# A change to a kernel

A Trainium2 kernel in raw Bass. Each change is traced through the code before it is run; then its result is given, and at the end why.

## The inputs

From the reference program:

~~~python
D_MODEL = 1024
BATCH = 1
SEQ = 256
DEPTH = 1
EPS = 1e-6
GRID_W = 64
D_MIX = D_MODEL
GLA_HEADS = 4
GLA_DK = 64
GLA_DV = 128
GLA_KEY_WIDTH = GLA_HEADS * GLA_DK
GLA_WIDTH = GLA_HEADS * GLA_DV
GLA_GATE_RANK = 16
GLA_GATE_NORM = 16.0
GLA_CHUNK = 64
ATT_HEADS = 8
ATT_KV_HEADS = 2
ATT_HEAD_DIM = 64
ATT_WIDTH = ATT_HEADS * ATT_HEAD_DIM
ATT_KV_WIDTH = ATT_KV_HEADS * ATT_HEAD_DIM
Q_BLOCK = 128
ROPE_THETA = 10000.0
N_GROUPS = 8
EXPERTS_PER_GROUP = 8
N_EXPERTS = N_GROUPS * EXPERTS_PER_GROUP
TOP_K = 2
D_EXPERT = 512
MOE_BLOCK = 128
IN_SIZES = (GLA_KEY_WIDTH, GLA_KEY_WIDTH, GLA_WIDTH, GLA_WIDTH,
            GLA_GATE_RANK, GLA_GATE_RANK,
            ATT_WIDTH, ATT_KV_WIDTH, ATT_KV_WIDTH)
D_IN = 2336
N_MEM = 256
NORM_EPS = 1e-6
NEG_INF = -1e30
MIX_WIDTH = D_MODEL
MOBA_WIDTH = MIX_WIDTH // 2
RET_WIDTH = MIX_WIDTH - MOBA_WIDTH
MOBA_HEAD_DIM = 64
MOBA_HEADS = MOBA_WIDTH // MOBA_HEAD_DIM
MOBA_BLOCK = 256
MOBA_TOPK = 3
MOBA_Q_BLOCK = 32
def setup_inputs(seed=0):
    out = dict(first_inputs(seed))
    for name, value in second_inputs(seed + 1).items():
        if name != "x":
            out[name + "_2"] = value
    return out
def setup_inputs(seed=0):
    import zlib
    import numpy as np
    out = dict(_drawn_inputs(seed))
    spreads = {}
    factors = {'gla_up_fwd_bias': 2.936,
     'gla_out_gain': 3.78,
     'q_norm_gain': 2.859,
     'k_norm_gain': 2.768,
     'b_group': 4.863,
     'b_expert': 5.897,
     'att_out_gain': 4.025,
     'norm2_gain': 2.816}
    for name, (base, spread) in spreads.items():
        noise = np.random.default_rng([zlib.crc32(name.encode()), seed]).standard_normal(out[name].shape)
        drawn = base * np.exp(spread * noise) if base else spread * noise
        out[name] = __import__('jax').numpy.asarray(drawn.astype(out[name].dtype))
    for name, factor in factors.items():
        out[name] = (out[name] * factor).astype(out[name].dtype)
    return out
~~~

## The kernel

This version passes the check below. Parts that the changes do not touch are left out, as marked.

~~~python
from contextlib import ExitStack
import numpy as np
import concourse.bass as bass
from concourse import mybir
F32 = mybir.dt.float32
I32 = mybir.dt.int32
ALU = mybir.AluOpType
ACT = mybir.ActivationFunctionType
AX = mybir.AxisListType
P = 128
SEQ, D = 256, 1024
TT = SEQ // P
KD = D // P
EPS = 1e-6
GLA_H, GLA_DK, GLA_DV, GLA_CHUNK, GLA_RANK = 4, 64, 128, 64, 16
GATE_NORM = 16.0
GQA_H, GQA_KV, HD = 8, 2, 64
NG, EPG, NE, F_EXP = 8, 8, 64, 512
D_IN = 2336
# ... lines 20 to 32 left out
NB = NE // BATCH
MAX_ROUNDS = SEQ // TOK
NEG = -1e30
# ... lines 36 to 40 left out
MOE_UNITS = [(part, q) for q in range(BATCH) for part in ("gate", "up", "down")]
assert len(MOE_UNITS) == 2 * RING
def shape_constants():
# ... lines 44 to 52 left out
    cols = {
        "ident": np.eye(P, dtype=f),
        "neghalf": np.full((P, 32), -0.5),
        "cum_f": np.concatenate([fwd.astype(f) - ref_f, fwd], 1),
        "cum_b": np.concatenate([bwd.astype(f) - ref_b, bwd], 1),
        "rest_f": same & (s > t),
        "rest_b": same & (s < t),
# ... lines 60 to 66 stand in the diff
    pos = np.arange(SEQ)
    inv = (f(10000.0) ** (-np.arange(0, 32, 2, dtype=f) / f(32))).astype(f)
    ang = np.concatenate([(pos // 64).astype(f)[:, None] * inv, (pos % 64).astype(f)[:, None] * inv], -1).astype(f)
    cos, sin = np.cos(ang).astype(f), np.sin(ang).astype(f)
    by_tile = lambda a: a.reshape(TT, P, -1).transpose(1, 0, 2).reshape(P, -1)
    cols["gqa_cos"] = by_tile(np.repeat(cos, 2, axis=1))
    cols["gqa_sin"] = by_tile(sin)
    cols["gqa_nsin"] = by_tile(-sin)
    at, n = {}, 0
    for name, a in cols.items():
        at[name] = (n, n + a.shape[1])
        n += a.shape[1]
    c1 = np.concatenate([np.asarray(a, f) for a in cols.values()], 1)
# ... lines 80 to 99 left out
    mask = np.concatenate([fwd, fwd, bwd, bwd], 1).astype(np.int32)
    return c1, at, c2, at2, mask
def build(nc, t_in, consts, out):
    c1_at, c2_at = consts["c1_at"], consts["c2_at"]
    with ExitStack() as ctx:
# ... lines 105 to 128 left out
        def S(name):
            name = counted.get(name, (name,))[0]
            if name not in sems:
                sems[name] = ctx.enter_context(nc.semaphore(name))
            return sems[name]
        def at(name, value):
            _, base, stride = counted.get(name, (name, 0, 1))
            return S(name), base + stride * value
# ... lines 137 to 139 left out
        xT_ = sb("xT", KD * SEQ)
        xT = xT_.rearrange("p (k s) -> p k s", k=KD)
        mix_ = sb("mix", TT * D)
        mix = mix_.rearrange("p (t d) -> p t d", t=TT)
        big = sb("big", 6144)
        aux = sb("aux", 7680)
        c1 = sb("c1", consts["c1"].shape[1])
        c2 = sb("c2", KD * SEQ)
        gla_mask = sb("gla_mask", 4 * P, I32)
        row_gain = sb("row_gain", 2 * D).rearrange("p (r d) -> p r d", r=2)
        col_gain = sb("col_gain", 6 * KD).rearrange("p (r k) -> p r k", r=6)
# ... lines 151 to 153 left out
        def C1(name, lo=0, hi=None):
            a, b = c1_at[name]
            return c1[:, a + lo:(b if hi is None else a + hi)]
        def C2(name, lo=0, hi=None):
            a, b = c2_at[name]
            return c2[:, a + lo:(b if hi is None else a + hi)]
        ident = C1("ident")
        bank = [ctx.enter_context(nc.psum_tensor(f"bank{i}", [P, 512], F32)) for i in range(8)]
# ... lines 162 to 171 left out
        gain_rows = aux[0:6 * KD, 4096:4096 + P]
# ... lines 173 to 181 left out
        small = big[:, TT * D_IN:6144]
# ... lines 183 to 185 left out
        gla_gain = sb("gla_gain", GLA_DV)[:, :]
        qk_gain = small[:, 768:896]
        att_gain = small[:, 896:1408]
# ... lines 189 to 199 left out
        def cut(n):
            cut_at[0] += n
            return big[:, cut_at[0] - n:cut_at[0]]
# ... lines 203 to 209 stand in the diff
        gate_of = cut(2 * NE).rearrange("p (t e) -> p t e", t=TT)
        place = cut(2 * NE).rearrange("p (t e) -> p t e", t=TT)
        slots_now = cut(TOK)
        rounds_f = cut(8)
        sel = cut(2 * P).rearrange("p (t s) -> p t s", t=TT)
        sel_gate = cut(2 * P).rearrange("p (t s) -> p t s", t=TT)
        sel_gateT = cut(2 * P)
        xg = cut(KD * P).rearrange("p (k s) -> p k s", k=KD)
        eg = cut(2 * P).rearrange("p (i c) -> p i c", i=2)
        hx = cut(2 * P).rearrange("p (i j f) -> p i j f", i=2, j=4)
# ... lines 220 to 281 left out
        def _(sp):
            for t in range(TT):
                sp.dma_start(x[:, t, :], x_rows[:, t, :]).then_inc(S(f"x_in{t}"), 16)
            for g, (c, n) in enumerate(IN_UNITS):
                src = chunks(t_in["w_in"][0])[:, :, c:c + n]
                dst = slot(g)[:, 0:KD * n].rearrange("p (k c) -> p k c", k=KD)
                if g == 0:
                    sp.dma_start(dst[:, 0:4, :], src[:, 0:4, :]).then_inc(S("w1_first"), 16)
                    sp.dma_start(dst[:, 4:8, :], src[:, 4:8, :]).then_inc(S("w1_in0"), 16)
                else:
                    sp.dma_start(dst, src).then_inc(S(f"w1_in{g}"), 16)
# ... lines 293 to 297 left out
            def moe_load(u, expert):
                part, _ = MOE_UNITS[u]
# ... lines 300 to 332 left out
            for u, (src, view, signal, value) in enumerate(post):
                if u < RING:
                    part, q = MOE_UNITS[u + RING]
                    sp.wait_ge(S("moe_d" if part == "down" else "moe_gu"), rounds * NE + (q + 2 - BATCH))
                else:
                    sp.wait_ge(*at(post[u - RING][2], post[u - RING][3]))
                dst = view(slot(G2 + u))
                if isinstance(src, tuple):
                    for w in range(2):
                        sp.dma_start(dst[:, :, w, :], src[w]).then_inc(S(f"w2_in{u % RING}"), 16)
                else:
                    h = src.shape[1] // 2
                    sp.dma_start(dst[:, 0:h, :], src[:, 0:h, :]).then_inc(S(f"w2_in{u % RING}"), 16)
                    sp.dma_start(dst[:, h:, :], src[:, h:, :]).then_inc(S(f"w2_in{u % RING}"), 16)
# ... lines 347 to 351 left out
        def _(pool):
            def load(dst, src, name):
                pool.dma_start(dst, src).then_inc(S(name), 16)
# ... lines 355 to 358 left out
            W = GLA_H * GLA_DK
            load(gate_up[0:16, 0:W], t_in["gla_up_fwd"][0], "gateup_in")
# ... lines 361 to 371 stand in the diff
            def rstd(name, n, width, col, ready):
                pool.wait_ge(*at(f"{name}_ss", ready))
                pool.tensor_scalar(stat[:, col:col + n], stat[:, col:col + n], 1.0 / width, EPS, ALU.mult,
                                   ALU.add).then_inc(S("pool_chain"), 1)
                pool_chain[0] += 1
                pool.wait_ge(*at("pool_chain", pool_chain[0]))
                pool.tensor_tensor(stat[:, col:col + n], stat[:, col:col + n], C1("neghalf", 0, n),
# ... lines 379 to 381 left out
                rstd_tile("n1", t, 0)
# ... lines 383 to 388 stand in the diff
                pool.wait_ge(*at("mm_rstd", t + 1))
# ... lines 390 to 393 left out
            load(row_gain[:, 1, :], t_in["final_gain"].rearrange("(o d) -> o d", o=1).to_broadcast([P, D]), "finalgain_in")
            rstd_tile("att", 0, 2, 512)
            for t in range(TT):
                rstd("gla", GLA_H, GLA_DV, 8 + GLA_H * t, t + 1)
# ... lines 398 to 427 left out
        def _(pe):
            def transposes(name, src, t, b0=None):
                if b0 is None:
                    pe.wait_ge(*at(f"{name}_n", t + 1))
                    b0 = 4 + 2 * t
                for k in range(KD):
                    i = pe.transpose(bank[b0 + k // 4][:, (k % 4) * P:(k % 4 + 1) * P],
                                     src[:, t, k * P:(k + 1) * P], ident)
                i.then_inc(S(f"{name}_tp"), 1)
            def wait_T(name, t):
                pe.wait_ge(*at(f"{name}_Ta", t + 1))
                pe.wait_ge(*at(f"{name}_Tv", t + 1))
# ... lines 440 to 451 left out
            def linear_T(name, g, rhsT, j0=0, tiles=slice(0, SEQ)):
                w = slot(g).rearrange("p (k c) -> p k c", k=KD)
                lo, hi = tiles.start, tiles.stop
# ... lines 455 to 500 left out
            def in_products():
# ... lines 502 to 515 stand in the diff
                                i.then_inc(S("in_mm"), 1)
                            yield
            def key_products():
# ... lines 519 to 521 left out
                for j in range(4):
# ... lines 523 to 525 left out
                    if j >= 2:
                        pe.wait_ge(*at("ck_ev", j - 1))
# ... lines 528 to 537 left out
            def project(n):
                for _ in range(n):
                    next(in_steps)
            def keys(n):
                for _ in range(n):
                    next(key_steps)
            pe.wait_ge(*at("c1_in", 16))
            for t in range(TT):
# ... lines 546 to 564 stand in the diff
                          stop=True).then_inc(S("gate_mm"), 1)
            project(12)
            def decay_sums(i4):
# ... lines 568 to 570 left out
                for t in range(TT):
                    i = pe.matmul(bank[6 + i4 % 2][:, t * SEQ:(t + 1) * SEQ],
                                  la[:, t, di * SEQ + r * P:di * SEQ + (r + 1) * P],
                                  C1("cum_f" if di == 0 else "cum_b"), start=True, stop=True)
                i.then_inc(S("sum_mm"), 1)
            pe.wait_ge(*at("c1_rest", 16))
# ... lines 577 to 590 left out
            for t in range(TT):
                pe.wait_ge(*at(f"in_ev{t}", 3))
# ... lines 593 to 628 left out
            def gqa_values(n):
                pe.wait_ge(*at("gqa_PT", n + 1))
                if n == 4:
                    pe.wait_ge(*at("att_o", 1))
# ... lines 633 to 651 left out
            def gla_chunk_kv(di):
                pe.wait_ge(*at("key_rest", di + 1))
                if di == 0:
                    pe.wait_ge(*at("gla_masked", GLA_H))
                    for t in range(TT):
                        pe.wait_ge(*at(f"in_ev{t}", 4))
# ... lines 658 to 669 left out
            def gla_out(t):
# ... lines 671 to 673 left out
                for h in range(GLA_H):
                    r, o = h // 2, 64 * (h % 2)
                    b = bank[6 + h % 2]
                    dst = b[:, r * P:(r + 1) * P]
# ... lines 678 to 691 left out
            for n in range(10):
# ... lines 693 to 707 left out
                    gla_chunk_kv(n - 4)
                if n in (6, 7):
# ... lines 710 to 723 stand in the diff
            wait_T("mix", 1)
            product("out", xT, 0, 1, slot(OUT_G[0]).rearrange("p (k c) -> p k c", k=KD))
# ... lines 726 to 728 left out
            keys(4)
# ... lines 730 to 733 left out
            for t in range(TT):
# ... lines 735 to 739 left out
                if t == 0:
                    keys(4)
            keys(12)
            pe.wait_ge(*at("picked", 1))
            pe.matmul(bank[3][:, 0:NE], C1("before"), picked[:, 0, :], start=True, stop=True)
            pe.matmul(bank[3][:, NE:2 * NE], C1("before"), picked[:, 1, :], start=True, stop=False)
            pe.matmul(bank[3][:, NE:2 * NE], C1("ones"), picked[:, 0, :], start=False, stop=True)
# ... lines 747 to 754 stand in the diff
            with pe.Fori(0, rounds) as c, pe.Fori(0, NB) as b:
                it = c * NB + b
                def arrive(part, q):
                    u = MOE_UNITS.index((part, q))
                    pe.wait_ge(*at(f"moe_in{u % RING}", it * 32 + 16 * (u // RING + 1)))
# ... lines 760 to 769 left out
                    i.then_inc(S("moe_gu"), 1)
                def down(q):
# ... lines 772 to 777 stand in the diff
                    for k in range(4):
                        for m in range(4):
                            i = pe.matmul(bank[6 + q % 2][TOK * m:TOK * (m + 1), 0:SEQ],
                                          hT[:, q % 2, TOK * k:TOK * (k + 1)], w[:, k, SEQ * m:SEQ * (m + 1)],
# ... lines 782 to 790 stand in the diff
                        i = pe.matmul(bank[2 + k // 4][:, (k % 4) * P:(k % 4 + 1) * P], xn[:, t, k * P:(k + 1) * P],
# ... lines 792 to 797 stand in the diff
                    hidden_pair(q)
                    down(q)
                pe.wait_ge(*at("moe_selT", it + 1))
                pe.wait_ge(*at("moe_y_a", it * BATCH + BATCH))
                pe.wait_ge(*at("moe_y_v", it * BATCH + BATCH))
                for half in range(2):
                    for t in range(TT):
                        n = 2 * half + t
                        if n >= 2:
                            pe.wait_ge(*at("moe_xadd", it * 4 + n))
# ... lines 808 to 932 left out
        def _(act):
            A = nc.scalar.activation
            act_chain = [0]
            def link(i):
                i.then_inc(S("act_chain"), 1)
                act_chain[0] += 1
                act.wait_ge(*at("act_chain", act_chain[0]))
# ... lines 940 to 946 left out
            def evac_T(name, gain=None, dst=xT, tiles=range(TT), b0=(4, 6)):
                for t in tiles:
                    act.wait_ge(*at(f"{name}_tp", t + 1))
                    src = bank[b0[t]]
                    if gain is None:
                        i = A(dst[:, 0:4, t * P:(t + 1) * P], src[:, :].rearrange("p (k s) -> p k s", k=4), ACT.Copy)
                    else:
                        for k in range(4):
                            i = A(dst[:, k, t * P:(t + 1) * P], src[:, k * P:(k + 1) * P], ACT.Copy,
                                  scale=col_gain[:, gain, k:k + 1])
                    i.then_inc(S(f"{name}_Ta"), 1)
            def softmax(name, units, pr, key_tiles, score_banks, tile0_out=None):
                heads, NSB, NPR = units // TT, len(score_banks), pr.shape[1]
                for n in range(units):
# ... lines 961 to 965 left out
                    w = key_tiles(n // heads) * P
# ... lines 967 to 981 stand in the diff
                act.wait_ge(*at("in_mm", 2 * u + 1))
                A(proj[:, 0, c:c + n], bank[0][:, 0:n], ACT.Copy, scale=stat[:, 0:1]).then_inc(S("in_ev0"), 1)
# ... lines 984 to 989 stand in the diff
                link(A(gate_tmp[:, 0, t, :], bank[6 + t][:, :], ACT.Abs))
            for t in range(TT):
                i = A(gate_tmp[:, 1, t, :], gate_tmp[:, 0, t, :], ACT.Exp, scale=-1.0)
# ... lines 993 to 995 left out
            for t in range(TT):
                A(gqa_tmp[:, t, :, :].rearrange("p h d -> p (h d)"), proj[:, t, C_AQ:C_AV], ACT.Square
                  ).then_inc(S("gqa_sq"), 1)
            for t in range(TT):
                A(gate_tmp[:, 0, t, :], gate_tmp[:, 1, t, :], ACT.Ln, bias=1.0).then_inc(S("gate_ln"), 1)
# ... lines 1001 to 1027 left out
            def gla_copies(t):
                act.wait_ge(*at("gla_o", t + 1))
                for odd in range(2):
                    src = bank[6 + odd][:, 0:2 * P].rearrange("p (r d) -> p r d", r=2)
                    for dst, f, name in ((o_gla[:, t, :], ACT.Copy, "gla_oc"), (gate_tmp[:, 1, t, :], ACT.Square, "gla_sq")):
                        A(dst.rearrange("p (r o d) -> p r o d", r=2, o=2)[:, :, odd, :], src, f).then_inc(S(name), 1)
            def att_squares(t):
                act.wait_ge(*at("att_o", t + 1))
                square("att", o_att, 2, mem_junk[:, :, 0:512], t)
# ... lines 1037 to 1040 left out
            in_evac(4)
            gqa_exp(6)
# ... lines 1043 to 1059 stand in the diff
                square("n2", x, 4, mix, t)
                evac_T("n2", 5, tiles=(t,), b0=(4, 4))
                act.wait_ge(*at("n2_rstd", t + 1))
                A(xn[:, t, :].rearrange("p (k q) -> p q k", k=KD), x[:, t, :].rearrange("p (q k) -> p q k", k=KD), ACT.Copy,
                  scale=stat[:, 4 + t:5 + t]).then_inc(S("n2_n"), 1)
            act.wait_ge(*at("route_d", 1))
            A(rg[1], rg[0], ACT.Exp).then_inc(S("route_e"), 1)
            act.wait_ge(*at("route_d", 2))
            A(rs[6], rs[5], ACT.Exp).then_inc(S("route_e"), 1)
            for j in range(2, 4):
                keys(j)
            act.wait_ge(*at("moegain_in", 16))
            act.wait_ge(*at("rounds_ready", 1))
# ... lines 1073 to 1084 stand in the diff
                    act.wait_ge(*at("moe_d", it * BATCH + q + 1))
                    for m in range(2):
                        i = A(y_batch[TOK * q:TOK * (q + 1), SEQ * m:SEQ * (m + 1)],
                              bank[6 + q % 2][TOK * m:TOK * (m + 1), 0:SEQ], ACT.Copy)
                    i.then_inc(S("moe_y_a"), 1)
            squares("fin", x, 6, mix, lambda t: act.wait_ge(*at("moe_x", 1)))
            def evac_even(name, n, dst_of, bank_of, scale=1.0):
                for u in range(n):
                    act.wait_ge(*at(f"{name}_mm", 2 * u + 1))
                    A(dst_of(u), bank_of(u), ACT.Copy, scale=scale).then_inc(S(f"{name}_ev0"), 1)
            def two_chunks(dst, j):
                return dst[:, 2 * j:2 * j + 2, :].rearrange("p k s -> p (k s)")
            squares("pm", x, 38, mix, lambda t: act.wait_ge(*at("x_final", t + 1)))
# ... lines 1098 to 1101 left out
            A(two_chunks(r_qT, 0), bank[0][:, :], ACT.Copy).then_inc(S("r_T"), 1)
            act.wait_ge(*at("in2_mm", 11))
            A(proj2[:, 0, IN2_UNITS[5]:IN2_UNITS[5] + 512], bank[2][:, :], ACT.Copy).then_inc(S("in2_ev0"), 1)
            for r in range(2):
# ... lines 1106 to 1108 left out
                A(two_chunks(m_qT, r), bank[4 + r][:, :], ACT.Copy, scale=HD ** -0.5).then_inc(S("m_T"), 1)
# ... lines 1110 to 1112 left out
            A(ret_g, proj2[:, :, C_RG:C_RG + 512], ACT.Silu).then_inc(S("rg_silu"), 1)
            act.wait_ge(*at("ret_o", TT))
            for t in range(TT):
                A(r_square[:, t, :], bank[t][:, :], ACT.Square).then_inc(S("ret_sq"), 1)
            for t in range(TT):
                A(ret_o[:, t, :], bank[t][:, :], ACT.Copy).then_inc(S("ret_oc"), 1)
            softmax("moba", 16, m_probs, lambda t: t + 1, (2, 3, 0, 1))
            evac_T("mix2")
            def y_half(name, t):
                for u in range(2):
                    act.wait_ge(*at(f"{name}_mm", 2 * t + u + 1))
                    A(y[:, t, 512 * u:512 * (u + 1)], bank_y(name, u, t)[:, :], ACT.Copy).then_inc(S(f"{name}_ev{t}"), 1)
# ... lines 1125 to 1141 left out
            for j in range(KF):
# ... lines 1143 to 1145 left out
                A(ff_e[:, j % 4, :], bank[j % 4][:, 0:SEQ], ACT.Silu).then_inc(S("ff_silu"), 1)
# ... lines 1147 to 1150 left out
        def _(dve):
            V = nc.vector
            dve_chain = [0]
            def link(i):
                i.then_inc(S("dve_chain"), 1)
                dve_chain[0] += 1
                dve.wait_ge(*at("dve_chain", dve_chain[0]))
# ... lines 1158 to 1166 left out
            def evac_T(name, gain=None, dst=xT, tiles=range(TT), b0=(4, 6)):
                for t in tiles:
                    dve.wait_ge(*at(f"{name}_tp", t + 1))
                    src = bank[b0[t] + 1]
                    if gain is None:
                        i = V.tensor_copy(dst[:, 4:8, t * P:(t + 1) * P], src[:, :].rearrange("p (k s) -> p k s", k=4))
                    else:
                        i = V.tensor_tensor(dst[:, 4:8, t * P:(t + 1) * P], src[:, :].rearrange("p (k s) -> p k s", k=4),
                                            col_gain[:, gain, 4:8].unsqueeze(2).to_broadcast([P, 4, P]), ALU.mult)
                    i.then_inc(S(f"{name}_Tv"), 1)
# ... lines 1177 to 1191 left out
                output(1)
            def plain_max(name, score_banks):
# ... lines 1194 to 1200 stand in the diff
            def in_evac(u):
                c, n = IN_UNITS[u]
                dve.wait_ge(*at("in_mm", 2 * u + 2))
                V.tensor_scalar(proj[:, 1, c:c + n], bank[1][:, 0:n], stat[:, 1:2], None, ALU.mult
                                ).then_inc(S("in_ev1"), 1)
            in_evac(0)
# ... lines 1207 to 1212 stand in the diff
            qk = proj[:, :, C_AQ:C_AV].rearrange("p t (h d) -> p t h d", d=HD)
            dve.wait_ge(*at("gqa_sq", TT))
            V.tensor_reduce(stat[:, 16:16 + TT * NH].rearrange("p (t h) -> p t h", t=TT), gqa_tmp, AX.X, ALU.add
                            ).then_inc(S("gqa_ss"), 1)
            dve.wait_ge(*at("qkgain_in", 32))
            for a, b, g in ((0, GQA_H, 0), (GQA_H, NH, HD)):
                gain = qk_gain[:, g:g + HD].unsqueeze(1).unsqueeze(1).to_broadcast([P, TT, b - a, HD])
# ... lines 1220 to 1225 left out
            dve.wait_ge(*at("c1_rest", 16))
# ... lines 1227 to 1254 left out
            def gla_mask_scores(h):
                dve.wait_ge(*at("gla_sc", h + 1))
                V.copy_predicated(scores[:, h, :], gla_mask[:, :], bank[6 + h % 2][:, :]).then_inc(S("gla_masked"), 1)
# ... lines 1258 to 1272 left out
            def gqa_max(n):
                t, h = n // 4, GQA_PAIRS[n % 4][0]
                dve.wait_ge(*at("gqa_sc", n + 1))
                V.tensor_reduce(negmax[:, 8 * t + h:8 * t + h + 3:2], bank[2 + n % 2][:, :].rearrange("p (j s) -> p j s", j=2),
                                AX.X, ALU.max, negate=True).then_inc(S("gqa_nm"), 1)
# ... lines 1278 to 1282 left out
            def gqa_output(t):
                dve.wait_ge(*at("gqa_pv", 4 * (t + 1)))
                link(V.reciprocal(ersum[:, 8 * t:8 * t + 8], esum[:, 8 * t:8 * t + 8]))
                V.tensor_tensor(o_att[:, t, :].rearrange("p (h d) -> p h d", d=HD),
                                bank[5][:, :].rearrange("p (h d) -> p h d", d=HD),
                                ersum[:, 8 * t:8 * t + 8].unsqueeze(2).to_broadcast([P, 8, HD]), ALU.mult
                                ).then_inc(S("att_o"), 1)
            def gla_squares_sum(t):
                dve.wait_ge(*at("gla_sq", 2 * (t + 1)))
                V.tensor_reduce(stat[:, 8 + 4 * t:12 + 4 * t], gate_tmp[:, 1, t, :].rearrange("p (h d) -> p h d", h=GLA_H),
                                AX.X, ALU.add).then_inc(S("gla_ss"), 1)
# ... lines 1294 to 1298 left out
            def mix_tile(t):
                dve.wait_ge(*at("att_rstd", t + 1))
                V.scalar_tensor_tensor(mix[:, t, 512:1024], o_att[:, t, :], stat[:, 2 + t:3 + t], att_gain, ALU.mult, ALU.mult)
                dve.wait_ge(*at("gg_silu", t + 1))
                V.tensor_tensor(mix[:, t, 0:512], o_gla[:, t, :], gla_sg[:, t, :], ALU.mult).then_inc(S("mix_n"), 1)
# ... lines 1304 to 1318 left out
            dve.wait_ge(*at("mask_in", 16))
# ... lines 1320 to 1332 left out
            gqa_output(0)
# ... lines 1334 to 1338 left out
            dve.wait_ge(*at("glagain_in", 16))
            gla_squares_sum(0)
# ... lines 1341 to 1353 stand in the diff
                V.tensor_tensor(xs, xs, bank[(2 * u + t) % 4][:, :], ALU.add).then_inc(S(f"{name}_ev{t}"), 1)
            add_out("out", 0, 0)
            add_out("out", 0, 1)
            add_out("out", 1, 0)
            evac_T("n2", 5, tiles=(0,), b0=(4, 4))
            add_out("out", 1, 1)
            evac_T("n2", 5, tiles=(1,), b0=(4, 4))
            for t in range(TT):
                dve.wait_ge(*at("route_mm", t + 1))
                dve.wait_ge(*at("n2_rstd", t + 1))
                i = V.scalar_tensor_tensor(logits[:, t, :], bank[t][:, 0:72], stat[:, 4 + t:5 + t], b_route, ALU.mult, ALU.add)
# ... lines 1365 to 1371 stand in the diff
                link(V.tensor_reduce(top, src, AX.X, ALU.max))
                link(V.tensor_tensor(tmp, src, over(top, n), ALU.is_equal))
                link(V.tensor_tensor(tmp, tmp, rank, ALU.mult))
                link(V.tensor_reduce(rs[11], tmp, AX.X, ALU.max))
# ... lines 1376 to 1389 stand in the diff
            link(V.reciprocal(rs[4], rs[3]))
            dve.wait_ge(*at("route_e", 2))
            link(V.tensor_scalar(rs[7], rs[6], 1.0, None, ALU.add))
# ... lines 1393 to 1409 stand in the diff
            V.memset(stat[:, 123:124], 0.0).then_inc(S("moe_d"), 1)
# ... lines 1411 to 1437 stand in the diff
                    for q in range(BATCH):
                        dve.wait_ge(*at("moe_e", it * BATCH + q + 1))
# ... lines 1440 to 1443 left out
                        dve.wait_ge(*at("moe_h", it * BATCH + q + 1))
                        V.transpose(hT[:, q % 2, :], hx[:, q % 2, :, :].rearrange("p j f -> p (j f)")
                                    ).then_inc(S("moe_hT"), 1)
                        dve.wait_ge(*at("moe_d", it * BATCH + q + 1))
# ... lines 1448 to 1451 left out
                    for n in range(4):
                        half, t = n // 2, n % 2
# ... lines 1454 to 1460 stand in the diff
            V.memset(stat[:, 121:122], 0.0).then_inc(S("moe_x"), 1)
# ... lines 1462 to 1485 left out
            for c0, nh, hw, name in ((C_MQ, 2 * MOBA_H, 8, "moba"), (C_RQ, 2 * RET_H, 32, "ret")):
                v = proj2[:, :, c0:c0 + nh * HD].rearrange("p t (h d) -> p t h d", d=HD)
                lo, hi = v[:, :, :, 0:hw], v[:, :, :, hw:2 * hw]
# ... lines 1489 to 1497 left out
                V.tensor_tensor(hi, tmp[2], tmp[3], ALU.add).then_inc(S("rope"), 1)
# ... lines 1499 to 1511 left out
            V.tensor_reduce(stat[:, 40:48], r_square[:, :, :].rearrange("p t (h d) -> p (t h) d", h=RET_H), AX.X,
                            ALU.add).then_inc(S("ret_ss"), 1)
# ... lines 1514 to 1541 left out
            def add_normed(of, col, row, signal, t):
# ... lines 1543 to 1545 left out
                V.tensor_tensor(x[:, t, :], x[:, t, :], y[:, t, :], ALU.add).then_inc(S(signal), 1)
# ... lines 1547 to 1582 left out
def kernel(**inputs):
# ... lines 1584 to 1586 left out
    arrays, t_in = {}, {}
# ... lines 1588 to 1591 left out
        t_in[name] = dram(f"in_{name}_dram", np.ascontiguousarray(inputs[name]))
    c1, c1_at, c2, c2_at, mask = shape_constants()
    consts = {"c1": dram("const_1", c1), "c2": dram("const_2", c2), "mask": dram("const_mask", mask),
# ... lines 1595 to 1599 left out
~~~

## The check

Each version is built for the chip and then run in the instruction-level simulator with its race detector on. The run must end, and the outputs must be finite and agree with the reference within bounds. A version can fail by a data race, a semaphore race, a deadlock, NaN or inf, wrong values, a read of memory that it has not written, or a refusal by the build. The simulator fills memory that was never written with NaN and refuses most reads of bytes that still belong to an earlier tile.

## Change 1, to the kernel above

~~~diff
--- before.py
+++ after.py
@@ -60,7 +60,6 @@
         "before": s < t,
         "ones": np.ones((P, P)),
         "rank8": np.tile(NG - np.arange(NG), (P, 1)),
-        "rank64": np.tile(NE - np.arange(NE), (P, 1)),
         "slot": np.tile(np.arange(TOK), (P, 1)),
         "rounds": np.tile(TOK * np.arange(1, MAX_ROUNDS), (P, 1)),
     }
@@ -203,7 +202,8 @@
         w_route = aux[:, 6144:6144 + KD * 72].rearrange("p (k e) -> p k e", k=KD)
         b_route = aux[:, 6720:6792]
         logits = cut(2 * 72).rearrange("p (t e) -> p t e", t=TT)
-        rt = [cut(128).rearrange("p (t e) -> p t e", t=TT) for _ in range(5)]
+        rt = [cut(128).rearrange("p (t e) -> p t e", t=TT) for _ in range(3)]
+        r8 = [cut(16).rearrange("p (t e) -> p t e", t=TT) for _ in range(6)]
         rg = [cut(16).rearrange("p (t e) -> p t e", t=TT) for _ in range(4)]
         rs = [cut(TT) for _ in range(12)]
         picked = cut(2 * NE).rearrange("p (t e) -> p t e", t=TT)
@@ -361,11 +361,8 @@
             load(gate_up[16:32, W:2 * W], t_in["gla_up_bwd"][0], "gateup_in")
             load(gate_up[32:33, 0:W], t_in["gla_up_fwd_bias"], "gateup_in")
             load(gate_up[32:33, W:2 * W], t_in["gla_up_bwd_bias"], "gateup_in")
-            load(gla_mask[:, :], consts["mask"], "mask_in")
-            load(gla_gain, t_in["gla_out_gain"][0:1, :].to_broadcast([P, GLA_DV]), "glagain_in")
             load(qk_gain[:, 0:HD], t_in["q_norm_gain"][0:1, :].to_broadcast([P, HD]), "qkgain_in")
             load(qk_gain[:, HD:], t_in["k_norm_gain"][0:1, :].to_broadcast([P, HD]), "qkgain_in")
-            load(att_gain, t_in["att_out_gain"][0:1, :].to_broadcast([P, 512]), "attgain_in")
             pool_chain = [0]
             def rstd_tile(name, t, col, width=D):
                 rstd(name, 1, width, col + t, t + 1)
@@ -383,6 +380,9 @@
             pool.wait_ge(*at("w1_in0", 16))
             for t in range(TT):
                 load(mem[:, t, :], mem_rows[:, t, :], f"mem_in{t}")
+            load(gla_mask[:, :], consts["mask"], "mask_in")
+            load(gla_gain, t_in["gla_out_gain"][0:1, :].to_broadcast([P, GLA_DV]), "glagain_in")
+            load(att_gain, t_in["att_out_gain"][0:1, :].to_broadcast([P, 512]), "attgain_in")
             load(moe_gain, t_in["norm2_gain"][0].rearrange("(p k) -> p k", p=P), "moegain_in")
             for t in range(TT):
                 rstd_tile("mm", t, 36)
@@ -502,14 +502,14 @@
                 for u, (c, n) in enumerate(IN_UNITS):
                     w = slot(u)[:, 0:KD * n].rearrange("p (k c) -> p k c", k=KD)
                     pe.wait_ge(*at("w1_first" if u == 0 else f"w1_in{u}", 16))
-                    for t in range(TT):
-                        if u == 0:
+                    for lo, t in (((0, 0), (0, 1), (4, 0), (4, 1)) if u == 0 else ((0, 0), (0, 1))):
+                        if u > 0:
+                            pe.wait_ge(*at(f"in_ev{t}", u))
+                        elif lo == 0:
                             wait_T("n1", t)
-                        else:
-                            pe.wait_ge(*at(f"in_ev{t}", u))
-                        for k in range(KD):
-                            if (u, t, k) == (0, 0, 4):
-                                pe.wait_ge(*at("w1_in0", 16))
+                        elif t == 0:
+                            pe.wait_ge(*at("w1_in0", 16))
+                        for k in range(lo, lo + 4 if u == 0 else KD):
                             i = pe.matmul(bank[t][:, 0:n], xT[:, k, t * P:(t + 1) * P], w[:, k, :], start=(k == 0),
                                           stop=(k == KD - 1))
                             if k == KD - 1:
@@ -546,19 +546,22 @@
                 pe.wait_ge(*at(f"x_in{t}", 16))
                 transposes("n1", x, t, 4 + 2 * t)
                 if t == 0:
-                    pe.wait_ge(*at("colgain_in", 96))
-                    pe.transpose(bank[3][:, 0:6 * KD], gain_rows, ident[0:6 * KD, 0:6 * KD]).then_inc(S("colgain_tp"), 1)
+                    pe.wait_ge(*at("firstgain_in", 16))
+                    pe.transpose(bank[3][:, 0:KD], gain_rows[0:KD, :], ident[0:KD, 0:KD]).then_inc(S("colgain_tp"), 1)
             project(24)
             for t in range(TT):
                 pe.wait_ge(*at(f"in_ev{t}", 1))
             for t in range(TT):
                 i = pe.transpose(bank[6][0:32, t * P:(t + 1) * P], proj[:, t, C_Z:C_Z + 32], ident)
             i.then_inc(S("zT_tp"), 1)
+            pe.wait_ge(*at("colgain_in", 80))
+            pe.transpose(bank[7][:, 0:6 * KD], gain_rows, ident[0:6 * KD, 0:6 * KD]).then_inc(S("colgain_tp"), 1)
             for t in range(TT):
                 pe.wait_ge(*at("mm_n", t + 1))
                 transposes("mm", mem, t, 2 + 2 * t)
             project(6)
             pe.wait_ge(*at("zT_ev", 1))
+            pe.wait_ge(*at("colgain", 2))
             pe.wait_ge(*at("gateup_in", 64))
             for t in range(TT):
                 pe.matmul(bank[6 + t][:, :], zT[0:33, t * P:(t + 1) * P], gate_up[0:33, :], start=True,
@@ -710,14 +713,12 @@
                     gla_out(n - 6)
                 if n >= 8:
                     keys(8)
-            pe.wait_ge(*at("att_o", TT))
             pe.wait_ge(*at("mix_n", 1))
-            transposes("mix", mix, 0, 4)
-            keys(8)
-            wait_T("mix", 0)
+            transposes("mix", mix, 0, 2)
+            keys(10)
             pe.wait_ge(*at("mix_n", 2))
             transposes("mix", mix, 1, 4)
-            keys(8)
+            keys(10)
             for u in range(2):
                 pe.wait_ge(*at(f"w1_in{OUT_G[u] % RING}", 32))
                 product("out", xT, u, 0, slot(OUT_G[u]).rearrange("p (k c) -> p k c", k=KD))
@@ -747,8 +748,7 @@
             pe.matmul(bank[3][:, 2 * NE:3 * NE], C1("ones"), picked[:, 0, :], start=True, stop=False)
             pe.matmul(bank[3][:, 2 * NE:3 * NE], C1("ones"), picked[:, 1, :], start=False, stop=True
                       ).then_inc(S("place_mm"), 1)
-            keys(12)
-            pe.wait_ge(*at("ck_ev", 4))
+            keys(8)
             pe.wait_ge(*at("n2_n", TT))
             pe.wait_ge(*at("rounds_ready", 1))
             rounds = pe.value_load(rounds_i[0:1, 0:1], min_val=1, max_val=MAX_ROUNDS)
@@ -772,6 +772,8 @@
                     arrive("down", q)
                     w = slot(PRE_UNITS + MOE_UNITS.index(("down", q))).rearrange("p (k c) -> p k c", k=4)
                     pe.wait_ge(*at("moe_hT", it * BATCH + q + 1))
+                    if q == 0:
+                        pe.wait_ge(*at("ck_ev", 4))
                     if q >= 2:
                         pe.wait_ge(*at("moe_y_a", it * BATCH + q - 1))
                         pe.wait_ge(*at("moe_y_v", it * BATCH + q - 1))
@@ -782,9 +784,6 @@
                                           start=(k == 0), stop=(k == 3), tile_position=(0, TOK * m))
                     i.then_inc(S("moe_d"), 1)
                 pe.wait_ge(*at("moe_sel", it + 1))
-                for t in range(TT):
-                    i = pe.transpose(bank[5][:, t * P:(t + 1) * P], sel_gate[:, t, :], ident)
-                i.then_inc(S("moe_selT_tp"), 1)
                 pe.wait_ge(*at("moe_xadd", it * 4 + 1))
                 for k in range(KD):
                     for t in range(TT):
@@ -792,6 +791,10 @@
                                       sel[:, t, :], start=(t == 0), stop=(t == TT - 1))
                     if k % 4 == 3:
                         i.then_inc(S("moe_xg_mm"), 1)
+                pe.wait_ge(*at("moe_selg", it + 1))
+                for t in range(TT):
+                    i = pe.transpose(bank[5][:, t * P:(t + 1) * P], sel_gate[:, t, :], ident)
+                i.then_inc(S("moe_selT_tp"), 1)
                 pe.wait_ge(*at("moe_xg_a", it + 1))
                 pe.wait_ge(*at("moe_xg_v", it + 1))
                 for q in range(BATCH):
@@ -967,15 +970,17 @@
                     src = bank[score_banks[n % NSB]][:, 0:w] if name != "moba" else pr[:, n % NPR, 0:w]
                     A(pr[:, n % NPR, 0:w], src, ACT.Exp, bias=negmax[:, n:n + 1],
                       accum_out=esum[:, n:n + 1]).then_inc(S(f"{name}_exp"), 1)
+            act.dma_start(gain_rows[0:KD, :], t_in["norm1_gain"][0].rearrange("(k p) -> k p", p=P)
+                          ).then_inc(S("firstgain_in"), 16)
             act.dma_start(c1[:, 0:P + 32], consts["c1"][:, 0:P + 32]).then_inc(S("c1_in"), 16)
-            for r, name in enumerate(("norm1_gain", "g_pre_mix_2", "g_mem_2", "g_pre_cross_2", "g_pre_ffn_2",
+            for r, name in enumerate(("g_pre_mix_2", "g_mem_2", "g_pre_cross_2", "g_pre_ffn_2",
                                       "norm2_gain")):
-                act.dma_start(gain_rows[KD * r:KD * (r + 1), :], t_in[name][0].rearrange("(k p) -> k p", p=P)
+                act.dma_start(gain_rows[KD * (r + 1):KD * (r + 2), :], t_in[name][0].rearrange("(k p) -> k p", p=P)
                               ).then_inc(S("colgain_in"), 16)
             squares("n1", x, 0, mix, lambda t: act.wait_ge(*at(f"x_in{t}", 16)))
-            act.dma_start(c1[:, P + 32:], consts["c1"][:, P + 32:]).then_inc(S("c1_rest"), 16)
             act.wait_ge(*at("colgain", 1))
             evac_T("n1", 0)
+            act.dma_start(c1[:, P + 32:], consts["c1"][:, P + 32:]).then_inc(S("c1_rest"), 16)
             act.wait_ge(*at("n1_rstd", 1))
             def in_evac(u):
                 c, n = IN_UNITS[u]
@@ -984,6 +989,7 @@
             in_evac(0)
             squares("mm", mem, 36, mem_junk, lambda t: act.wait_ge(*at(f"mem_in{t}", 16)))
             in_evac(1)
+            act.wait_ge(*at("colgain", 2))
             evac_T("mm", 2, memT, b0=(2, 4))
             for t in range(TT):
                 act.wait_ge(*at("gate_mm", t + 1))
@@ -1043,17 +1049,17 @@
             gla_copies(0)
             gqa_exp(7)
             gla_copies(1)
-            for t in range(TT):
-                att_squares(t)
+            att_squares(0)
             for t in range(TT):
                 act.wait_ge(*at(f"in_ev{t}", 5))
                 A(gla_sg[:, t, :], proj[:, t, C_GG:C_GG + 512], ACT.Silu).then_inc(S("gg_silu"), 1)
+            att_squares(1)
             def keys(j):
                 act.wait_ge(*at("ck_mm", j + 1))
                 A(c_kT[:, 2 * j:2 * j + 2, :].rearrange("p k s -> p (k s)"), bank[6 + j % 2][:, :], ACT.Copy
                   ).then_inc(S("ck_ev"), 1)
             keys(0)
-            evac_T("mix", b0=(4, 4))
+            evac_T("mix", b0=(2, 4))
             keys(1)
             for t in range(TT):
                 act.wait_ge(*at(f"out_ev{t}", 2))
@@ -1073,12 +1079,12 @@
             rounds = act.value_load(rounds_i[0:1, 0:1], min_val=1, max_val=MAX_ROUNDS)
             with act.Fori(0, rounds) as c, act.Fori(0, NB) as b:
                 it = c * NB + b
-                act.wait_ge(*at("moe_selT_tp", it + 1))
-                A(sel_gateT, bank[5][:, 0:SEQ], ACT.Copy).then_inc(S("moe_selT"), 1)
                 act.wait_ge(*at("moe_xg_mm", it * 2 + 1))
                 for k in range(4):
                     i = A(xg[:, k, :], bank[2][:, k * P:(k + 1) * P], ACT.Copy, scale=moe_gain[:, k:k + 1])
                 i.then_inc(S("moe_xg_a"), 1)
+                act.wait_ge(*at("moe_selT_tp", it + 1))
+                A(sel_gateT, bank[5][:, 0:SEQ], ACT.Copy).then_inc(S("moe_selT"), 1)
                 for q in range(BATCH):
                     act.wait_ge(*at("moe_gu", it * BATCH + q + 1))
                     A(eg[:, q % 2, :], bank[q % 2][:, 0:P], ACT.Silu).then_inc(S("moe_e"), 1)
@@ -1194,7 +1200,7 @@
                 return lambda n: V.tensor_reduce(negmax[:, n:n + 1], bank[score_banks[n % len(score_banks)]][:, 0:SEQ], AX.X, ALU.max,
                                                  negate=True).then_inc(S(f"{name}_nm"), 1)
             dve.wait_ge(*at("colgain_tp", 1))
-            V.tensor_copy(col_gain[:, :, :].rearrange("p r k -> p (r k)"), bank[3][:, 0:6 * KD]).then_inc(S("colgain"), 1)
+            V.tensor_copy(col_gain[:, 0, :], bank[3][:, 0:KD]).then_inc(S("colgain"), 1)
             dve.wait_ge(*at("colgain", 1))
             evac_T("n1", 0)
             dve.wait_ge(*at("n1_rstd", 2))
@@ -1207,6 +1213,9 @@
             dve.wait_ge(*at("zT_one", 1))
             dve.wait_ge(*at("zT_tp", 1))
             V.tensor_copy(zT[0:32, :], bank[6][0:32, 0:SEQ]).then_inc(S("zT_ev"), 1)
+            dve.wait_ge(*at("colgain_tp", 2))
+            V.tensor_copy(col_gain[:, 1:, :].rearrange("p r k -> p (r k)"), bank[7][:, KD:6 * KD]).then_inc(S("colgain"), 1)
+            dve.wait_ge(*at("colgain", 2))
             evac_T("mm", 2, memT, b0=(2, 4))
             in_evac(1)
             NH = GQA_H + GQA_KV
@@ -1341,13 +1350,13 @@
             gqa_PT(7)
             gla_norm(0)
             in_evac(4)
-            gqa_output(1)
             dve.wait_ge(*at("attgain_in", 16))
             gla_squares_sum(1)
+            mix_tile(0)
             gla_norm(1)
-            mix_tile(0)
+            gqa_output(1)
             mix_tile(1)
-            evac_T("mix", b0=(4, 4))
+            evac_T("mix", b0=(2, 4))
             def add_out(name, t, u):
                 xs = x[:, t, 512 * u:512 * (u + 1)]
                 dve.wait_ge(*at(f"{name}_mm", 2 * t + u + 1))
@@ -1365,7 +1374,6 @@
             link(i)
             lg, le = logits[:, :, 0:NG], logits[:, :, NG:]
             rank8 = C1("rank8").unsqueeze(1).to_broadcast([P, TT, NG])
-            rank64 = C1("rank64").unsqueeze(1).to_broadcast([P, TT, NE])
             def over(v, n):
                 return v.unsqueeze(2).to_broadcast([P, TT, n])
             def first_max(dst, src, n, rank, top, tmp):
@@ -1376,14 +1384,19 @@
                 link(V.tensor_tensor(dst, tmp, over(rs[11], n), ALU.is_equal))
             first_max(rg[2], lg, NG, rank8, rs[0], rg[3])
             V.tensor_tensor(rg[0], lg, over(rs[0], NG), ALU.subtract).then_inc(S("route_d"), 1)
-            link(V.tensor_scalar(rg[3], rg[2], -NEG, NEG, ALU.mult, ALU.add))
+            of_group = rg[2].unsqueeze(3).to_broadcast([P, TT, NG, EPG])
+            def spread(dst, small):
+                return V.tensor_tensor(dst.rearrange("p t (g e) -> p t g e", g=NG), of_group,
+                                       small.unsqueeze(2).to_broadcast([P, TT, NG, EPG]), ALU.mult)
             link(V.tensor_tensor(rt[0].rearrange("p t (g e) -> p t g e", g=NG), le.rearrange("p t (g e) -> p t g e", g=NG),
-                                 rg[3].unsqueeze(3).to_broadcast([P, TT, NG, EPG]), ALU.add))
-            first_max(rt[1], rt[0], NE, rank64, rs[1], rt[2])
-            link(V.scalar_tensor_tensor(rt[3].rearrange("p t e -> p (t e)"), rt[1].rearrange("p t e -> p (t e)"), -3e38,
-                                        rt[0].rearrange("p t e -> p (t e)"), ALU.mult, ALU.add))
-            first_max(rt[4], rt[3], NE, rank64, rs[2], rt[2])
-            V.tensor_tensor(picked, rt[1], rt[4], ALU.add).then_inc(S("picked"), 1)
+                                 of_group, ALU.mult))
+            link(V.tensor_reduce(r8[0], rt[0].rearrange("p t (g e) -> p t e g", g=NG), AX.X, ALU.add))
+            first_max(r8[1], r8[0], EPG, rank8, rs[1], r8[2])
+            link(V.scalar_tensor_tensor(r8[3].rearrange("p t e -> p (t e)"), r8[1].rearrange("p t e -> p (t e)"), -3e38,
+                                        r8[0].rearrange("p t e -> p (t e)"), ALU.mult, ALU.add))
+            first_max(r8[4], r8[3], EPG, rank8, rs[2], r8[2])
+            link(V.tensor_tensor(r8[5], r8[1], r8[4], ALU.add))
+            spread(picked, r8[5]).then_inc(S("picked"), 1)
             V.tensor_tensor(rs[5], rs[2], rs[1], ALU.subtract).then_inc(S("route_d"), 1)
             dve.wait_ge(*at("route_e", 1))
             link(V.tensor_reduce(rs[3], rg[1], AX.X, ALU.add))
@@ -1393,17 +1406,18 @@
             link(V.reciprocal(rs[8], rs[7]))
             link(V.tensor_tensor(rs[9], rs[4], rs[8], ALU.mult))
             link(V.tensor_tensor(rs[10], rs[9], rs[6], ALU.mult))
-            link(V.tensor_tensor(rt[1], rt[1], over(rs[9], NE), ALU.mult))
-            link(V.tensor_tensor(rt[4], rt[4], over(rs[10], NE), ALU.mult))
-            link(V.tensor_tensor(gate_of, rt[1], rt[4], ALU.add))
             dve.wait_ge(*at("place_mm", 1))
-            link(V.tensor_tensor(rt[0], bank[3][:, 0:2 * NE].rearrange("p (t e) -> p t e", t=TT), picked, ALU.mult))
-            link(V.tensor_scalar(rt[2], picked, -1.0, None, ALU.add))
-            link(V.tensor_tensor(place, rt[0], rt[2], ALU.add))
             link(V.tensor_reduce(rs[3][0:1, 0:1], bank[3][0:1, 2 * NE:3 * NE], AX.X, ALU.max))
             link(V.tensor_scalar(rounds_f[0:1, 0:7], C1("rounds")[0:1, :], rs[3][0:1, 0:1], 1.0, ALU.is_lt, ALU.add,
                                  accum_out=rounds_f[0:1, 7:8]))
             V.tensor_copy(rounds_i[0:1, 0:1], rounds_f[0:1, 7:8]).then_inc(S("rounds_ready"), 1)
+            V.tensor_scalar(rt[2], picked, -1.0, None, ALU.add)
+            link(V.tensor_tensor(rt[0], bank[3][:, 0:2 * NE].rearrange("p (t e) -> p t e", t=TT), picked, ALU.mult))
+            V.tensor_tensor(place, rt[0], rt[2], ALU.add)
+            V.tensor_tensor(r8[1], r8[1], over(rs[9], EPG), ALU.mult)
+            link(V.tensor_tensor(r8[4], r8[4], over(rs[10], EPG), ALU.mult))
+            link(V.tensor_tensor(r8[1], r8[1], r8[4], ALU.add))
+            spread(gate_of, r8[1])
             link(V.tensor_copy(slots_now, C1("slot")))
             V.memset(stat[:, 120:121], 0.0).then_inc(S("moe_xadd"), 1)
             V.memset(stat[:, 122:123], 0.0).then_inc(S("moe_gu"), 1)
@@ -1411,27 +1425,24 @@
             dve.wait_ge(*at("moegain_in", 16))
             dve.wait_ge(*at("rounds_ready", 1))
             rounds = dve.value_load(rounds_i[0:1, 0:1], min_val=1, max_val=MAX_ROUNDS)
-            LINKS = TT
             with dve.Fori(0, rounds) as c:
                 with dve.Fori(0, NB) as b:
                     it = c * NB + b
-                    links = [0]
-                    def mlink(i):
-                        i.then_inc(S("moe_chain"), 1)
-                        links[0] += 1
-                        dve.wait_ge(*at("moe_chain", it * LINKS + links[0]))
                     for t in range(TT):
-                        mlink(V.tensor_tensor(
+                        i = V.tensor_tensor(
                             sel[:, t, :].rearrange("p (q j) -> p q j", q=BATCH),
                             slots_now.unsqueeze(1).to_broadcast([P, BATCH, TOK]),
                             place[:, t, bass.ds(b * BATCH, BATCH)].unsqueeze(2).to_broadcast([P, BATCH, TOK]),
-                            ALU.is_equal))
+                            ALU.is_equal)
+                    i.then_inc(S("moe_sel"), 1)
+                    dve.wait_ge(*at("moe_sel", it + 1))
+                    for t in range(TT):
                         i = V.tensor_tensor(
                             sel_gate[:, t, :].rearrange("p (q j) -> p q j", q=BATCH),
                             sel[:, t, :].rearrange("p (q j) -> p q j", q=BATCH),
                             gate_of[:, t, bass.ds(b * BATCH, BATCH)].unsqueeze(2).to_broadcast([P, BATCH, TOK]),
                             ALU.mult)
-                    i.then_inc(S("moe_sel"), 1)
+                    i.then_inc(S("moe_selg"), 1)
                     dve.wait_ge(*at("moe_xg_mm", it * 2 + 2))
                     V.tensor_tensor(xg[:, 4:8, :], bank[3][:, :].rearrange("p (k s) -> p k s", k=4),
                                     moe_gain[:, 4:8].unsqueeze(2).to_broadcast([P, 4, P]), ALU.mult).then_inc(S("moe_xg_v"), 1)
@@ -1454,7 +1465,6 @@
                         xs = x[:, t, half * 512:(half + 1) * 512]
                         dve.wait_ge(*at("moe_cmb", it * 4 + n + 1))
                         V.tensor_tensor(xs, xs, bank[2 + n % 2][:, :], ALU.add).then_inc(S("moe_xadd"), 1)
-                    assert links[0] == LINKS
                 V.tensor_scalar(slots_now, slots_now, float(TOK), None, ALU.add).then_inc(S("moe_round"), 1)
                 dve.wait_ge(*at("moe_round", c + 1))
             dve.wait_ge(*at("moe_xadd", rounds * (4 * NB) + 1))
~~~

### Trace

1. Hunks in order.
- `rank64` leaves the constants. `rt` shrinks from 5 to 3 buffers and `r8` (6 of 16 columns) is added.
- Pool: the loads of `gla_mask`, `gla_gain` and `att_gain` move behind the `mem` loads.
- PE: the u=0 products are split by k halves over banks 0/1. The gain transpose is split in two (bank 3, then bank 7), with `firstgain_in` and `colgain_in` 80.
- PE: the mix transposes use banks 2/3 for tile 0 and 4/5 for tile 1. The waits on `att_o` TT and `wait_T("mix", 0)` go, and the `keys` counts change.
- PE MoE: the `ck_ev` 4 wait moves into `down`. The `sel_gate` transposes move behind the gather and use a new `moe_selg`.
- ACT: DMA split, `c1_rest` moved, `colgain` 2 wait, `att_squares` reordered, `evac_T("mix", b0=(2, 4))`, MoE copies swapped.
- DVE: two `col_gain` copies, `mix_tile(0)` before `gqa_output(1)`, routing on 8 columns, fewer links, `moe_chain` dropped.

2. Space and constants. Old scratch is 5*128 = 640 columns, new is 3*128 + 6*16 = 480, so later cuts move down by 160. The printed routing lines use `rt[0]`, `rt[2]` and `r8[0..5]` only, all of which exist. `ident` and `neghalf` still fill the first P + 32 columns of `c1`, so the `c1_in` load still covers what it must.

3. u=0 products. Tuples (0,0), (0,1), (4,0), (4,1) give 4 steps each, 16 in all, as before. `lo + 4 if u == 0 else KD` ends at 4, 4, 8, 8. Starts hit k=0 in banks 0 and 1; stops hit k=7, t=0 then t=1, so `in_mm` is 1 then 2. Does interleaving break accumulation? The Trainium skill's PSUM page confines a `first_mm` clear to its own bank, and these are two banks. `w1_in0` is waited at (4,0), before any k ≥ 4. `project(24)` still ends after u=1, t=0.

4. Gains. `firstgain_in` reaches 16 from one load; `colgain_in` reaches 5*16 = 80. Rows 8(r+1) keep index 2 for `g_mem_2` and 5 for `norm2_gain`. The first transpose reads rows 0:8 only, disjoint from the later loads. The second writes bank 7, whose last reader is DVE in `evac_T("n1")`; PE passed `wait_T("n1", 1)` in `project(24)`. The copy then reads `bank[7][:, KD:6 * KD]` and raises `colgain` to 2. PE waits for 2 before the gate matmul enters bank 7, and ACT and DVE wait for 2 before using gain 2. Does something overwrite `gain_rows` meanwhile? `mem_junk` is written by ACT in that interval, and its placement is left out, so that point stays open.

5. Progress at the front. DVE waits `colgain_tp` 2 after `zT_ev`; PE issues that transpose before the `mm` transposes and needs only `colgain_in`, whose DMAs ACT issued at the start. ACT's `in_evac(1)` needs `in_mm` 3, issued in `project(24)`. DVE's `in_evac(1)` comes after `evac_T("mm")` and needs `in_mm` 4, reached in `project(12)`; the gate matmuls before it wait for neither. No cycle appears.

6. Moved Pool loads. `mask_in`, `glagain_in` and `attgain_in` are each still waited by DVE before use; `att_gain` is first read in `mix_tile(0)`, after `attgain_in` 16.

7. Mix on DVE and banks 2/3. `mix_tile(0)` needs `o_att` tile 0 (`gqa_output(0)`, earlier) and `att_rstd` 1, and ACT runs `att_squares(0)` before needing `att_o` 2. `gqa_output(1)` follows without waiting on `mix_tp`, so there is no cycle. PE writes banks 2/3 after `mix_n` 1, which DVE issues after `gqa_PT(7)`, itself behind exp 7 and the maxima. Tile 1 uses banks 4/5 after `mix_n` 2, which follows DVE's read of bank 5 in `gqa_output(1)`.

8. Mix on PE, after the change:
`transposes("mix", mix, 0, 2)`, `keys(10)`, wait `mix_n` 2, `transposes("mix", mix, 1, 4)`, `keys(10)`, then for u in 0, 1: wait `w1_in`, `product("out", xT, u, 0, ...)`.
The product reads `xT` tile 0. Its writers are ACT `evac_T("mix", b0=(2, 4))` for k 0..3, signalling `mix_Ta`, and DVE for k 4..7, signalling `mix_Tv`. The removed `wait_T("mix", 0)` was the wait on both. Does anything else imply them?

9. Candidates for that order.
- `mix_n` 2 comes from DVE's `mix_tile(1)`, which is before DVE's `evac_T("mix", ...)` in program order. It implies nothing about `mix_Tv` or `mix_Ta`.
- Key steps: 16 (n = 8, 9) + 20 = 36, which puts 4 steps in j=2. That j waits `ck_ev` j-1 = 1, raised by ACT's `keys(0)`, which stands before ACT's `evac_T("mix")`. No order.
- `w1_in` 32 for the OUT slots is a weight load on SP; its printed code has no link to `mix_Ta`.
- `product` itself: its body is left out. The tile 1 call is still preceded by an explicit `wait_T("mix", 1)`, printed at the call site, which points to no such wait inside.

10. Follow the failure. After the tile 1 transposes PE has 10 key matmuls and then reads `xT[:, k, 0:128]`. ACT may still be in `gla_sg` Silu or `att_squares(1)`, since both stand before `evac_T("mix")`. The old contents are finite leftovers, so NaN need not arise; the read and write are simply unordered. The u=1, t=0 product also goes to bank (2*1+0)%4 = 2, while ACT's tile 0 evacuation reads bank 2 with no wait between. The PSUM page calls such a same-bank TensorE write and ScalarE read a collision, so there are two unordered pairs.

11. Remaining key counts. Total 16+10+10+4+4+12+8 = 64, matching the old 16+8+8+4+4+12+12. `ck_ev` 4 is waited before the first `down` writes bank 6.

12. Routing. Multiplying `le` by the one-hot `rg[2]` and summing over g leaves the chosen group's 8 logits; `rank8` resolves ties the same way. `spread` places the picks back as g*8+e, with three free dims per operand. `rt[2]` is unlinked but precedes a linked op on the same in-order engine, the same form as the loops closed by `link(i)`. `gate_of` and `place` are covered by the linked `slots_now` copy.

13. MoE loop. `sel` is waited with `moe_sel` it+1 before `sel_gate` reads it. PE waits `moe_selg` before its transposes, and ACT's `moe_xg_a` then `moe_selT` matches PE order. Bank 3's `place_mm` results are read before DVE's first `moe_sel`, which PE awaits. This closes.

14. Weighing. Routing, gains and the MoE reorder hold on the printed lines. The missing `wait_T("mix", 0)` leaves `xT` tile 0 and bank 2 unordered between PE and the evacuators, and the race detector should meet it first. Wrong values could follow from the same place, but the race ranks above them.

Verdict before the run: it fails with a data race (chance of passing: 5 in 100).

### Result

The version failed with a data race.

~~~text
RaceCondition: Single-core race (core 0)
READ(xT) without proper synchronization with prior op WRITE(xT) which is Activation instruction #84, but this READ is only synchronized with Activation instructions through #83.
Prior Instruction I-2755 : ACT Activation wait:S[all_tp]>=5 out=[dt.float32@xT_set:[[2048, 128], [256, 4], [1, 128]]] in=[dt.float32@bank2_set:[[512, 128], [1, 512]], 0, 1, 0] func=ActivationFunctionType.Copy  update:S[all_Ta]++1
Current Instruction I-954 :  PE Matmult wait:S[w1_in1]>=32 out=[dt.float32@bank0_set:[[512, 128], [1, 512]]] in=[dt.float32@ring_set+4096:[[24576, 128], [1, 512]], dt.float32@xT_set:[[2048, 128], [1, 128]]] start_tensor_calc=True stop_tensor_calc=False tile_size=(128, 128) tile_position=(0, 0) 
~~~

## Trying a fix

Steps 8 to 10 found this fault. ACT #84, I-2755, waits `all_tp` 5 and copies bank 2 into `xT`, the tile 0 mix evacuation; PE I-954 writes bank 0 from `xT`, synchronized through #83. Restoring `wait_T("mix", 0)` before the product loop also orders banks 2 and 3.

~~~diff
--- before.py
+++ after.py
@@ -720,4 +720,5 @@
             transposes("mix", mix, 1, 4)
             keys(10)
+            wait_T("mix", 0)
             for u in range(2):
                 pe.wait_ge(*at(f"w1_in{OUT_G[u] % RING}", 32))
~~~

PE then holds both tile 0 halves before any output product reads `xT` or overwrites bank 2 or 3. No cycle appears: the evacuators need `mix_tp` 1, and ACT's `keys(0)` needs only the 16 key steps already issued. The tile 1 transposes still go ahead of the wait. Key counts and space do not change. The remaining risk is a second fault in the routing or expert loop, which the failed run had not reached; the printed lines there close. Chance of passing: 88 in 100.

The patched version passed the check.

The pass confirms, in the simulator, that the tile 0 wait closes the race and that the rest of the change holds beside it, though the patched version was not run on a chip. The patch cures the fault and adds no more order than tile 0 needs: the wait stands behind the tile 1 transposes and the second `keys(10)`, so that overlap stays. No hunk was tested alone. The claim on banks 2 and 3 is inferred from `add_out`, since `product` is left out. By the banks in `add_out`, only bank 2 needs the restored wait: bank 3 takes the u = 1 product of tile 1, which by the printed order should stand behind `wait_T("mix", 1)`, though its call is left out.

## Why change 1 failed

The rule that decides the case is that a read of what another engine wrote must be ordered behind that write's completion, by a wait on it or on something that follows it. The message shows it, and the Trainium skill's overview ("The Big Picture") says that engines order each other only through semaphores. Before the change, `wait_T("mix", 0)` stood after the `keys(8)` that follows the tile 0 mix transposes, and it covered both evacuators. A chip could multiply stale `xT` (not run).

The trace in hindsight. Steps 8 and 9 decided it: the removed wait had no substitute.

Step 10 is false in "ACT may still be in `gla_sg` Silu or `att_squares(1)`". By step 9's own count, 16 + 20 = 36 key steps put PE behind `ck_ev` 1, so `keys(0)` is done and both of those stand before it; only the evacuation may be outstanding.

Its second pair, the u=1 product into bank 2 against ACT's read, rests on the left-out body of `product`. The bank is inferred from `add_out`, and the wait in the patched version orders it too.

The patched version's pass settles, for the simulator, step 4's open point on `gain_rows` and `mem_junk`, and supports steps 12 and 13.

To carry over. When a wait is dropped while work between a producer and a consumer is reordered, check that the remaining waits imply each engine's last write to the part of the buffer that the consumer reads; a wait on an earlier instruction of that engine, here `ck_ev`, does not.
